# A change to a kernel

A Trainium2 kernel in raw Bass. Each change is traced through the code before it is run; then its result is given, and at the end why.

## The inputs

From the reference program:

~~~python
D_MODEL = 2048
BATCH = 1
SEQ = 256
DEPTH = 1
N_MIXERS = 4
GROUP_WIDTH = D_MODEL // N_MIXERS
N_HEADS_GLA = 4
N_HEADS_GDN = 4
N_POOL_GROUPS = 4
N_HEADS_FOX = 4
HEAD_DIM = GROUP_WIDTH // 4
GLA_KEY_DIM = HEAD_DIM // 2
GLA_GATE_RANK = 16
GLA_GATE_TAU = 16.0
GDN_CONV = 4
POOL_WINDOWS = (2, 4, 8, 16)
POOL_GROUP_DIM = GROUP_WIDTH // N_POOL_GROUPS
CHUNK = 64
FOX_BLOCK = 128
D_FF = 256 * int(math.ceil(8 * D_MODEL / 3 / 256))
FFN_CONV = 3
EPS = 1e-6
IN_SPLITS = (
    N_HEADS_GLA * GLA_KEY_DIM,
    N_HEADS_GLA * GLA_KEY_DIM,
    GROUP_WIDTH,
    GROUP_WIDTH,
    GLA_GATE_RANK,
    3 * GROUP_WIDTH,
    GROUP_WIDTH,
    N_HEADS_GDN,
    N_HEADS_GDN,
    GROUP_WIDTH,
    GROUP_WIDTH,
    GROUP_WIDTH,
    GROUP_WIDTH,
    N_HEADS_FOX,
)
IN_WIDTH = sum(IN_SPLITS)
SPLIT_IDX = tuple(sum(IN_SPLITS[:i + 1]) for i in range(len(IN_SPLITS) - 1))
HEAD_DIM_2 = 64
NSA_HEADS = 16
NSA_KV_HEADS = 2
NSA_HPG = NSA_HEADS // NSA_KV_HEADS
NEG = -1e30
def setup_inputs(seed=0):
    out = dict(first_inputs(seed))
    for name, value in second_inputs(seed + 1).items():
        if name != "x":
            out[name + "_2"] = value
    return out
def setup_inputs(seed=0):
    import zlib
    import numpy as np
    out = dict(_drawn_inputs(seed))
    spreads = {}
    factors = {'gla_w_lr': 3.4,
     'gla_b_lr': 8.0,
     'gla_norm': 4.491,
     'gdn_a_log': 6.163,
     'gdn_norm': 5.134,
     'pool_scale': 3.726,
     'fox_f_bias': 116.848,
     'ffn_conv_b': 8.0,
     'attn_norm_2': 7.218,
     'cmp_pos_k_2': 8.0,
     'sinks_2': 38.136,
     'ffn_norm_2': 41.7,
     'final_norm_2': 22.082,
     'cmp_pos_v_2': 8.0}
    for name, (base, spread) in spreads.items():
        noise = np.random.default_rng([zlib.crc32(name.encode()), seed]).standard_normal(out[name].shape)
        drawn = base * np.exp(spread * noise) if base else spread * noise
        out[name] = jnp.asarray(drawn.astype(out[name].dtype))
    for name, factor in factors.items():
        out[name] = (out[name] * factor).astype(out[name].dtype)
    return out
~~~

## The kernel

This version passes the check below. Parts that the changes do not touch are left out, as marked.

~~~python
from contextlib import ExitStack
import concourse.bass as bass
import numpy as np
from concourse import mybir
ALU = mybir.AluOpType
ACT = mybir.ActivationFunctionType
F32 = mybir.dt.float32
I32 = mybir.dt.int32
U32 = mybir.dt.uint32
X_AXIS = mybir.AxisListType.X
P = 128
T = 256
NT = T // P
D = 2048
KT = D // P
# ... lines 16 to 41 left out
VEC = {
# ... lines 43 to 48 left out
VROWS = (120, 120, 120, 48)
LEVELS = (1, 2, 4, 8, 16, 32)
def tables():
# ... lines 52 to 55 left out
    cols["ident"] = np.eye(P)
# ... lines 57 to 63 left out
        cols[f"level{n}"] = (i[:, None] // (2 * n) == i[None, :] // (2 * n)) & (i[:, None] // n % 2 == 0) & (i[None, :] // n % 2 == 1)
    cols["level1_t"] = cols["level1"].T
    row, col = i[:, None] % CH, np.arange(CH)[None, :]
    cols["gla_mask"] = (row <= col) & (row // SUB == col // SUB)
    spread = np.zeros((P, P + SUB))
    spread[:CH, SUB - 1:CH:SUB] = 1
    spread[CH:, CH + SUB - 1:P:SUB] = 1
    cols["spread"] = spread
    inv = np.array([[1.0 / min(t + 1, w) for t in range(16)] for w in WINS])
    cols["pool_inv"] = np.broadcast_to(inv.reshape(1, 64), (P, 64))
    reset = np.ones((P, T))
    reset[:, ::CH] = 0
    cols["scan_reset"] = reset
    dist = 255 - np.arange(384)
    f = np.float32
    large = 16 + (np.log(np.maximum(dist, 1).astype(f) / f(16)) / f(np.log(2048 / 16)) * f(16)).astype(np.int32)
    bucket = np.where(dist < 16, dist, np.minimum(large, 31))
    hot = np.zeros((P, 384))
    for m in range(256):
        hot[bucket[m], m] = 1
    cols["bucket"] = hot
    neg = np.zeros((P, 384))
    neg[:, dist < 0] = -BIG
    neg[16:32, dist >= 128] = -BIG
    cols["bias_neg"] = neg
    t = i[:, None] + P * np.arange(NT)[None, :]
    cols["cmp_valid"] = t >= 31
    cols["iota16"] = np.broadcast_to(np.arange(16.0), (P, 16))
    at, off = {}, 0
    for name, c in cols.items():
        at[name] = (off, c.shape[1])
        off += c.shape[1]
    return at, np.concatenate([np.asarray(c, np.float32) for c in cols.values()], axis=1)
TAB_AT, TAB = tables()
STEPS = {
    "fox_vec": (("fox_lf", 1), ("fox_cum_out", 1), ("fox_logit", 4), ("fox_max", 1), ("fox_p", 2)),
    "gla_vec": (("gla_z_out", 1), ("gla_b", 1), ("gla_kd", 1), ("gla_ke", 1)),
    "gla_act": (("gla_eb", 1), ("gla_ekd", 1)),
    "gdn_pe": (("qk_sum", 1), ("gdn_cum", 1), ("gdn_rows", 1), ("gdn_kk", 1), ("k_turned", 1), ("v_turned", 1), ("inv_turned", 1)),
    "gdn_act": (("gdn_beta", 1), ("gdn_alog", 1), ("conv0", 1), ("conv_silu", 1), ("qk_sq", 1), ("qk_ln", 1), ("qk_root", 1), ("gdn_ecum", 1),
# ... lines 104 to 110 stand in the diff
STEPS |= {f"reuse{s}": ((name, n), (f"free{s}", 0)) for s, (name, n) in enumerate((
    ("pair_diff", 4), ("pair_exp", 4), ("pair_q", 4), ("pair_used", 4), ("inv_off", 5), ("inv_x", 10), ("inv_x_out", 10), ("inv_delta", 10)))}
STEPS |= {"reuse8": (("inv_new", 10), ("weights", 0))}
STEP_OF = {name: (shared, sum(n for _, n in steps[:j])) for shared, steps in STEPS.items() for j, (name, _) in enumerate(steps)}
class Chain:
    def __init__(self, eng, at, own):
        self.eng, self.at, self.own, self.n, self.turn = eng, at, own, {}, None
    def __call__(self, ins, name=None, wait=True):
        name = name or self.own
        ins.then_inc(self.at(name, 0)[0], 1)
        self.n[name] = self.n.get(name, 0) + 1
        if wait:
            turn = self.turn * self.per[name] if self.turn is not None and self.per[name] != 1 else self.turn
            self.eng.wait_ge(*self.at(name, self.n[name] if self.turn is None else turn + self.n[name]))
    def begin(self, i, **per):
        self.per, self.turn, self.before = per, i, dict(self.n)
    def end(self, turns):
        for name, n in self.n.items():
            passed = n - self.before.get(name, 0)
            assert passed == self.per.get(name, 0), (name, passed)
            self.n[name] = n + (turns - 1) * passed
        self.turn = None
def build(nc, a, out, scratch, shifted):
    ctx = ExitStack()
    sb = lambda n, s, d=F32: ctx.enter_context(nc.sbuf_tensor(n, s, d))
    sems = {}
    def sem(name):
        name = STEP_OF[name][0] if name in STEP_OF else name
        if name not in sems:
            sems[name] = ctx.enter_context(nc.semaphore(name))
        return sems[name]
    def at(name, n):
        return sem(name), n + STEP_OF[name][1] if name in STEP_OF else n
    tab = sb("tab", [P, TAB.shape[1]])
    tb = lambda name, w=None: tab[:, TAB_AT[name][0]:TAB_AT[name][0] + (w or TAB_AT[name][1])]
    ident = tb("ident")
    ones = tb("ones")
    vrows = sb("vrows", [P, 4, P])
    vcols = sb("vcols", [P, 4, P])
    vc = lambda name, k=0, n=1: vcols[:, VEC[name][0], VEC[name][1] + k:VEC[name][1] + k + n]
# ... lines 151 to 153 left out
    hT = sb("hT", [P, KT, T])
# ... lines 155 to 162 left out
    ps = ctx.enter_context(nc.psum_tensor("ps", [P, 8, NB], F32))
# ... lines 164 to 180 left out
    pool = carve(hT[:].rearrange("p k t -> p (k t)"), {"u": (4, T + 16), "w": (4, T + 16), "w2": (4, T + 16), "pw": (4, P), "w_lr": (1, T)})
# ... lines 182 to 189 left out
    flat_hT = hT[:].rearrange("p k t -> p (k t)")
# ... lines 191 to 215 left out
    gdn |= carve(hT[:].rearrange("p k t -> p (k t)"), {"k_end": (2, 8, P), "k_w": (8, P), "v_b": (8, P)})
# ... lines 217 to 231 left out
    hst = carve(vrows[:].rearrange("p a b -> p (a b)"), {
# ... lines 233 to 257 left out
    out_gain = hT[:].rearrange("p k t -> p (k t)")[:, 0:D]
    row_slots = [flat_proj[:, D * s:D * (s + 1)] for s in range(4)] + [arena[:, 4608 + D * s:4608 + D * (s + 1)] for s in range(4)]
    ROWS = len(row_slots)
    row_in = lambda n: at(f"row{n % ROWS}", 16 * (n // ROWS + 1))
    row_free = lambda n: at(f"free{n % ROWS}", n // ROWS + 2)
    at_u, pick_u, part_u = (peer[n].bitcast(U32) for n in ("at_u", "pick_u", "part_u"))
    expert = peer["expert"].bitcast(I32)
    block = ctx.enter_context(nc.Block())
    @block.sync
    def _(sp):
        def load(name, dst, src):
            sp.dma_start(dst, src).then_inc(sem(name), 16)
        load("c_in", c_col[:], a["c"].rearrange("(p k) -> p k", k=KT))
        load("x_in", x[:], a["x"].rearrange("(t p) d -> p t d", p=P))
        load("tab_in", tab[:], a["tab"])
        load("tab_in", rel[:], a["rel_bias_2"])
        def slot_load(view, u, s, first, cols, w, turn=0):
            if not first:
                sp.wait_ge(*at("unit_used", turn + (u + s - SLOTS + 1)))
            sp.dma_start(ring[:, s, :, 0:w], view[:, KS * s:KS * (s + 1), cols]).then_inc(sem(f"slot{s}"), 16)
        for name, (tile, r0, n) in VEC.items():
            src = {"norm_mix": "norm_mix", "norm_ffn": "norm_ffn", "attn_norm": "attn_norm_2", "ffn_norm2": "ffn_norm_2",
                   "gdn_conv": "gdn_conv", "gla_b": "gla_b_lr", "gla_norm": "gla_norm", "gdn_norm": "gdn_norm",
                   "pool_scale": "pool_scale", "conv01": "ffn_conv_w", "pos_k": "cmp_pos_k_2", "pos_v": "cmp_pos_v_2",
                   "conv2": "ffn_conv_w", "conv_b": "ffn_conv_b", "b_mod1": "b_mod", "b_mod2": "b_mod", "norm_final": "norm_final"}[name]
            skip = {"conv2": 88, "b_mod2": 48}.get(name, 0)
            load("rows_in", vrows[r0:r0 + n, tile, :], a[src].rearrange("(r c) -> r c", c=P)[skip:skip + n, :])
        for j, (src, n) in enumerate((("fox_f_bias", 4), ("gdn_dt_bias", 4), ("gdn_a_log", 4), ("sinks_2", 16))):
            load("small_in", small[:, 4 * j:4 * j + n], a[src].partition_broadcast(P))
        def stream(view, blk, n, tail, col0=0):
            with sp.Fori(0, n) as i:
                for s in range(SLOTS):
                    slot_load(view, blk * SLOTS, s, False, bass.ds(i * NB + col0, NB), NB, i * SLOTS)
            if tail:
                for s in range(SLOTS):
                    slot_load(view, (blk + n) * SLOTS, s, False, slice(n * NB + col0, n * NB + col0 + tail), tail)
        def first_load(q, b):
            if q:
                sp.wait_ge(*at("unit_used", SLOTS * (q - 1) + b + 1))
            sp.dma_start(ring[:, b, :, 0:FIRST], w1v["w_in"][:, KS * q:KS * (q + 1), FIRST * b:FIRST * (b + 1)]).then_inc(sem(f"slot{b}"), 16)
        def in2_loads(first, end):
            for b in range(first, end):
# ... lines 300 to 306 stand in the diff
        for g in range(2):
            load("gate_bias_in", gates[0:1, g, :], a["b_mod"].rearrange("(g n) -> g n", n=D)[2 + 3 * g:3 + 3 * g, :])
        sp.wait_ge(*at("bias_rows", 1))
        sp.dma_start(scratch, bias_rows).then_inc(sem("bias_saved"), 16)
        for q in range(1, SLOTS):
            for b in range(SLOTS):
                first_load(q, b)
        stream(w1v["w_in"], BLK["in1"] + SLOTS, 7, W1 - SLOTS * FIRST - 7 * NB, SLOTS * FIRST)
        sp.wait_ge(*at("unit_used", SLOTS * BLK["out1"]))
        load("mixer_w_in", w_lr, a["gla_w_lr"])
        load("mixer_w_in", pool["pw"], a["pool_w"].rearrange("g c d -> c g d"))
        def out1_load(u):
            b, part = OUT1[u]
            if u >= SLOTS:
                sp.wait_ge(*at("unit_used", SLOTS * BLK["out1"] + u - SLOTS + 1))
            sp.dma_start(ring[:, u % SLOTS, :, :], w1v["w_out"][:, KS * part:KS * (part + 1), NB * b:NB * (b + 1)]).then_inc(sem(f"slot{u % SLOTS}"), 16)
        for u in range(SLOTS):
            out1_load(u)
        sp.wait_ge(*at("fox_out", 4))
        for half in range(2):
            for c in range(4):
                load("gla_v_in", gla["v"][CH * half:CH * (half + 1), c, :],
                     proj[CH * (c % 2):CH * (c % 2 + 1), c // 2, GLA_V:GLA_V + 512])
        sp.wait_ge(*at("bias_saved", 16))
        sp.dma_start(shifted, bass.AP(scratch.tensor, 0, [[384, 32], [0, P], [1, 384]])).then_inc(sem("bias_saved"), 16)
        for u in range(SLOTS, len(OUT1)):
            out1_load(u)
        sp.wait_ge(*at("x_done", 1))
        load("norm_in", gates[:, 0, :], a["norm_final"].partition_broadcast(P))
        with sp.Fori(0, 11) as i:
            for m, name in enumerate(("ffn_w_gate", "ffn_w_up")):
                for s in range(SLOTS):
                    slot_load(w1v[name], (BLK["up"] + m) * SLOTS, s, False, bass.ds(i * NB, NB), NB, i * (2 * SLOTS))
        wd = a["ffn_w_down"].rearrange("(j s p) n -> p j s n", s=SLOTS, p=P)
        with sp.Fori(0, DOWN) as i:
            for s in range(SLOTS):
                sp.wait_ge(*at("unit_used", i * SLOTS + (BLK["down"] * SLOTS + s - SLOTS + 1)))
                sp.dma_start(ring[:, s, :, :], wd[:, bass.ds(i, 1), s, :].rearrange("p o (k n) -> p (o k) n", n=NB)).then_inc(sem(f"slot{s}"), 16)
        in2_loads(0, 2)
        sp.wait_ge(*at("x_done", 5))
        for m, name in enumerate(("cmp_w1_k_2", "cmp_w1_v_2")):
            load("cmp_w_in", hyb["w1"][:, m], a[name].rearrange("(j p) n -> p j n", p=P))
        for m, name in enumerate(("cmp_w2_k_2", "cmp_w2_v_2")):
            for c in range(2):
                load("cmp_w_in", hst["w2"][:, m, DK * c:DK * (c + 1)], a[name])
        sp.wait_ge(*at("bias_saved", 32))
        load("bias_in", hyb["bias"], bass.AP(shifted.tensor, P - 1, [[383, P], [P * 384, 32], [1, T]]))
        in2_loads(2, 7)
        sp.wait_ge(*at("x_done", 6))
# ... lines 356 to 358 left out
        sp.wait_ge(*at("unit_used", SLOTS * (BLK["wq"] + 4)))
        load("norm_in", out_gain, a["final_norm_2"].partition_broadcast(P))
        for t in range(NT):
            for half in range(2):
                cols = slice(D // 2 * half, D // 2 * (half + 1))
                sp.wait_ge(*at("out_row", 2 * t + half + 1))
                sp.dma_start(out[0, P * t:P * (t + 1), cols], x[:, t, cols]).then_inc(sem("out_saved"), 16)
        sp.wait_ge(*at("out_saved", 64))
    @block.gpsimd
    def _(pool_eng):
# ... lines 369 to 373 left out
        for j in range(4, MOD_UNITS):
            pool_eng.wait_ge(*at("mod_used", j - 3))
            mod_load(slice(0, MB), j)
        with pool_eng.Fori(1, 10) as i:
            for j in range(MOD_UNITS):
                pool_eng.wait_ge(*at("mod_used", i * MOD_UNITS + (j - 3)))
# ... lines 380 to 395 left out
        for g, win in enumerate(WINS):
# ... lines 397 to 403 left out
        for n in range(2):
            for j in range(MOD_UNITS):
                if n or j >= 4:
                    pool_eng.wait_ge(*at("mod_used", MOD_EARLY + n * MOD_UNITS + j - 3))
                pool_eng.dma_start(mod["late"][:, j % 4], w_mod[:, 2 * j:2 * j + 2, (10 + n) * MB:(11 + n) * MB]).then_inc(sem(f"mod_slot{j % 4}"), 16)
        def q_in(i, past):
            for k, col in enumerate((QA, QB)):
# ... lines 411 to 446 left out
    def _(act):
# ... lines 448 to 450 left out
        act.activation(c_col[:], c_col[:], ACT.Silu).then_inc(sem("cond"), 1)
        def norm(n, scaled=True):
            for t in range(NT):
                act.activation(xs[:, t], x[:, t], ACT.Square, accum_out=stat[:, t:t + 1]).then_inc(sem("squares"), 1)
            act.wait_ge(*at("mean_sq", n + 1))
            act.activation(stat[:, 4:6], stat[:, 2:4], ACT.Sqrt).then_inc(sem("root"), 1)
            if not scaled:
                return
            act.wait_ge(*at("squares", 2 * n + 2))
            act.wait_ge(*at("rstd", n + 1))
            act.activation(xs[:, 1], x[:, 1], ACT.Copy, scale=stat[:, 7:8]).then_inc(sem("xs_act"), 1)
        def norm_cols(n, scale, shift):
            for g in range(0, 8, 2):
                act.wait_ge(*at("hT_turned", n * 8 + g + 1))
                for k in range(2):
                    f = 2 * g + k
                    ins = act.activation(hT[:, f, :], ps[:, g % 4, T * k:T * (k + 1)], ACT.Identity, scale=scale[:, f:f + 1],
                                         bias=shift[:, f:f + 1] if shift is not None else 0.0)
                ins.then_inc(sem("hT_act"), 1)
        def raw_cols(n, g, bank, scale):
            act.wait_ge(*at("hT_turned", 16 + 4 * (n - 2) + g + 1))
            for k in range(KS):
                f = KS * g + k
                ins = act.activation(hT[:, f, :], ps[:, bank + k // 2, T * (k % 2):T * (k % 2 + 1)], ACT.Copy, scale=scale[:, f:f + 1])
            ins.then_inc(sem("hT_act"), 1)
        def evac(blk, n, dst, tail, tiles=1, col0=0, scale=None):
            def one(turn, cols, b, w):
                act.wait_ge(*at("unit_used", turn + SLOTS * (blk + b + 1)))
                pair = 2 * (b % 2)
                if scale is None:
                    ins = act.copy(dst[:, 0:tiles, cols], ps[:, pair:pair + tiles, 0:w])
                else:
                    ins = act.activation(dst[:, 0, cols], ps[:, pair, 0:w], ACT.Copy, scale=scale)
                ins.then_inc(sem("evac_act"), 1)
            with act.Fori(0, n // 2) as i:
                for b in range(2):
                    one(i * (2 * SLOTS), bass.ds(i * (2 * NB) + b * NB + col0, NB), b, NB)
            if n % 2:
                one(0, slice((n - 1) * NB + col0, n * NB + col0), n - 1, NB)
            if tail:
# ... lines 491 to 503 stand in the diff
                ins = act.activation(hT[:, f, :], hT[:, f, :], ACT.Identity, scale=mod_col[:, 16 + f:17 + f], bias=mod_col[:, f:f + 1])
            ins.then_inc(sem("hT_act"), 1)
        for b in range(SLOTS):
            act.wait_ge(*at("unit_used", SLOTS * (SLOTS - 1) + b + 1))
            act.copy(proj[:, :, FIRST * b:FIRST * (b + 1)], ps[:, 2 * b:2 * b + 2, 0:FIRST]).then_inc(sem("evac_act"), 1)
        evac(BLK["in1"] + SLOTS, 7, proj, W1 - SLOTS * FIRST - 7 * NB, tiles=2, col0=SLOTS * FIRST)
        def taken(g):
            act.wait_ge(*at("turned", g + 1))
            return ps[:, g % (4 if g < GDN_T else 2), :]
        act_turn = lambda ins: ins.then_inc(sem("turn_act"), 1)
        def log1p_exp(n, e, out):
            act.wait_ge(*at("abs_z", n + 1))
            link(act.activation(e, e, ACT.Exp, scale=-1.0), "exp_z")
            link(act.activation(out, e, ACT.Ln, bias=1.0), "ln_z")
        act.wait_ge(*at("mod_used", MOD_EARLY))
        for j in range(2):
            act_turn(act.activation(fox["q"][:, 2 * j:2 * j + 2, :], taken(FOX_T + j).rearrange("p (h t) -> p h t", h=2), ACT.Copy, scale=HD ** -0.5))
        log1p_exp(0, fox["e"], fox["l"])
        act.wait_ge(*at("fox_max", 1))
        fm, fs = fox["max"][:, 0, :], fox["sum"][:, 0, :]
        for h in range(4):
            for t in range(NT):
                part = fox["logit"][:, h, (0, P)[t]:(P, 3 * P)[t]]
                act.activation(part, part, ACT.Exp, bias=fm[:, 4 * t + h:4 * t + h + 1], accum_out=fs[:, 4 * t + h:4 * t + h + 1])\
                   .then_inc(sem("fox_exp"), 1)
        for h in range(4):
            act.wait_ge(*at("fox_pT", h + 1))
            act.copy(fox["pT"][:, h, :], ps[:, 5 + h % 2, 0:384]).then_inc(sem("fox_pT_out"), 1)
        for g in range(4):
            act.wait_ge(*at("pool_y", 1))
            act.activation(yT[:, 8 + g, :], ps[:, 5 + g // 2, T * (g % 2):T * (g % 2 + 1)], ACT.Copy, scale=vc("pool_scale", g))\
               .then_inc(sem("pool_out"), 1)
        act.wait_ge(*at("fox_out", 4))
        act.wait_ge(*at("fox_pT_out", 4))
        act_turn(act.activation(gla["q"], taken(GLA_T).rearrange("p (h t) -> p h t", h=2), ACT.Copy, scale=DK ** -0.5))
        for j in range(2):
            act_turn(act.activation(gla["gate"][:, 2 * j:2 * j + 2, :], taken(GLA_T + 2 + j).rearrange("p (h t) -> p h t", h=2), ACT.Silu))
        log1p_exp(1, gla["e"], gla["e"])
        act.wait_ge(*at("gla_b", 1))
        act.activation(gla["z"], gla["b"], ACT.Exp).then_inc(sem("gla_eb"), 1)
# ... lines 544 to 548 left out
        for n in range(4):
            act.wait_ge(*at("pair_diff", n + 1))
            act.activation(pair_buf(n), pair_buf(n), ACT.Exp).then_inc(sem("pair_exp"), 1)
            if n == 1:
                for b in range(2):
                    act.wait_ge(*at("ke_turned", b + 1))
                    act.copy(gla["ke_tok"][0:CH, 4 * b:4 * b + 4, :], ps[0:CH, 5 + b, :].rearrange("p (n d) -> p n d", d=P)).then_inc(sem("ke_tok"), 1)
# ... lines 556 to 576 left out
        for q in range(2):
            act.wait_ge(*at("gate_sum", q + 1))
            act.copy(gate_pairs[:, q], ps[:, 4 + 2 * q:6 + 2 * q, :]).then_inc(sem("gate_out"), 1)
# ... lines 580 to 605 left out
        act.copy(flat("inv")[:, 0:NB], ps[:, 4, :])
        act.copy(flat("inv")[:, NB:2 * NB], ps[:, 5, :]).then_inc(sem("inv_out"), 1)
        for lv in range(1, len(LEVELS)):
            for j in range(2):
                act.wait_ge(*at("inv_x", 2 * lv - 1 + j))
                act.copy(flat("X")[:, NB * j:NB * (j + 1)], ps[:, 4 + j, :]).then_inc(sem("inv_x_out"), 1)
        act.wait_ge(*at("gdn_w", 1))
        act.copy(flat("wT")[:, 0:NB], ps[:, 6, :])
        act.copy(flat("wT")[:, NB:2 * NB], ps[:, 7, :]).then_inc(sem("gdn_w_out"), 1)
        head_norm(1, gdn["sq"].rearrange("p a b -> p (a b)")[:, 0:1024])
        def residual_evac(blk, ev, turned=None):
            for i in range(4):
# ... lines 618 to 620 left out
                act.copy(ffn["y"][:, 0, :], ps[:, 2 * (i % 2), :]).then_inc(sem("evac_act"), 1)
# ... lines 622 to 640 left out
        for q in range(2, 4):
            act.wait_ge(*at("gate_sum", q + 1))
            act.copy(gate_pairs[:, q], ps[:, 2 * q - 4:2 * q - 2, :]).then_inc(sem("gate_out"), 1)
        act.wait_ge(*at("up_free", 12))
        for j in range(2):
            act.copy(ffn["act"][:, j], act_store[:, 4 * j:4 * j + 4, :]).then_inc(sem("staged"), 1)
        with act.Fori(2, DOWN - 1, 2) as i:
            for par in range(2):
                act.wait_ge(*at("unit_used", i * SLOTS + SLOTS * (BLK["down"] - 1 + par)))
                act.copy(ffn["act"][:, par], act_store[:, bass.ds(i * 4 + 4 * par, 4), :]).then_inc(sem("staged"), 1)
        act.wait_ge(*at("unit_used", SLOTS * (BLK["down"] + DOWN - 2)))
        act.copy(ffn["act"][:, 0], act_store[:, 4 * (DOWN - 1):4 * DOWN, :]).then_inc(sem("staged"), 1)
# ... lines 653 to 691 left out
        def turned_out(i, past, u, more):
# ... lines 693 to 699 left out
            act.copy(hyb["pT"][0:r, u % 2, 0:n, :], ps[0:r, 4 + u % 2, 0:P * n].rearrange("p (a b) -> p a b", b=P)).then_inc(sem("att_pT"), 1)
# ... lines 701 to 708 left out
        def attended(i, past, k, u):
            act.wait_ge(*at("att_pv", at_unit(i, past, u + 2)))
            act.copy(yT[:, bass.ds(i + (past + 8 * k), 1), :], ps[:, 6 + k, 0:T].unsqueeze(1)).then_inc(sem("att_out"), 1)
# ... lines 712 to 736 left out
                cols = slice(D // 2 * half, D // 2 * (half + 1))
                act.wait_ge(*at("x_done", 8 + 2 * t + half))
                act.activation(xs[:, t, cols], x[:, t, cols], ACT.Square, accum_out=stat[:, 2 * half + t:2 * half + t + 1]).then_inc(sem("squares"), 1)
            act.wait_ge(*at("mean_sq", 6 + t))
            act.activation(stat[:, 4 + t:5 + t], stat[:, 2 + t:3 + t], ACT.Sqrt, scale=1.0 / D, bias=stat[:, 30:31]).then_inc(sem("root"), 1)
        def take_head(h):
            if h % 2:
                act.wait_ge(*at("unit_used", SLOTS * (BLK["wq"] + h // 2 + 1)))
            else:
                act.wait_ge(*at("wq_even", h // 2 + 1))
            pair = 4 + 2 * (h % 2)
            act.copy(peer["q"][:, h % 2], ps[:, pair:pair + 2, 0:T]).then_inc(sem("wq_out"), 1)
            act.wait_ge(*at("keys_scored", h + 1))
            if h == 0:
                act.wait_ge(*at("xs_scaled", 1))
            scored = ps[:, pair:pair + 2, T:2 * T].rearrange("p t (s n) -> p t s n", s=2)
            act.activation(peer["score"][:, h], scored[:, 0], ACT.Copy, scale=stat[:, 6:7]).then_inc(sem("score_out"), 1)
            act.activation(later[:, 2 * h:2 * h + 2, :], scored[:, 1], ACT.Copy, scale=stat[:, 7:8]).then_inc(sem("later_out"), 1)
        take_head(0)
        take_head(1)
        best_exp(0)
        for h in range(2, EARLY):
            take_head(h)
        best_exp(1)
        for g in range(GS):
            act.wait_ge(*at("h_done", g + 1))
            h = peer["h"][:, 0, TOP * g:TOP * (g + 1)]
            act.activation(h, h, ACT.Gelu_apprx_tanh).then_inc(sem("h_gelu"), 1)
            act.wait_ge(*at("weights", g + 1))
            if g:
                act.wait_ge(*v_added(g - 1))
            for j, r in enumerate(by_pe(g)):
                act.activation(diag[:, j, :], ident, ACT.Copy, scale=peer["weight"][:, 0, TOP * g + r:TOP * g + r + 1]).then_inc(sem("diag_out"), 1)
            if g == HEADS + 1:
                last_norm(0)
            if g + 2 < GS:
                best_exp(g + 2)
            if EARLY + g < HEADS:
                take_head(EARLY + g)
        act.activation(stat[:, 12:13], stat[:, 30:31], ACT.Sqrt)
        last_norm(1)
# ... lines 778 to 787 stand in the diff
            pe.wait_ge(*at("mod_used", used))
            for j in range(n):
                ins = pe.matmul(dst[:, j:j + 1], flat_acc[:, P * (first + j):P * (first + j + 1)], ones[:, 0:1], start=fresh, stop=True, skip_group_check=True)
            ins.then_inc(sem("mod_sum"), 1)
        def norm_turn(n):
            pe.wait_ge(*at("xs_vec", n + 1))
            pe.wait_ge(*at("xs_act", n + 1))
            for g in range(8):
                if g >= 4:
                    pe.wait_ge(sem("hT_vec" if g % 2 else "hT_act"), n * 4 + (g - 4) // 2 + 1)
                for k in range(2):
                    for t in range(NT):
                        f = 2 * g + k
                        ins = pe.transpose(ps[:, g % 4, (NT * k + t) * P:(NT * k + t + 1) * P], xs[:, t, P * f:P * (f + 1)], ident)
                ins.then_inc(sem("hT_turned"), 1)
            pe.wait_ge(*at("hT_act", n * 4 + 4))
            pe.wait_ge(*at("hT_vec", n * 4 + 4))
        def raw_turn(n, g, bank):
            for k in range(KS):
                for t in range(NT):
                    f = KS * g + k
                    ins = pe.transpose(ps[:, bank + k // 2, T * (k % 2) + P * t:T * (k % 2) + P * (t + 1)], x[:, t, P * f:P * (f + 1)], ident)
            ins.then_inc(sem("hT_turned"), 1)
        def project(lhs, blk, ev, n, tail, by_vec=True, begin=None):
            def one(i, step, b, w, between=None):
                pe.wait_ge(*at("evac_act", i * step + (ev + b + 1)))
                if by_vec:
                    pe.wait_ge(*at("evac_vec", i * step + (ev + b + 1)))
                for s in range(SLOTS):
                    if between:
                        between(b, s)
                    pe.wait_ge(sem(f"slot{s}"), i * (16 * step) + 16 * (blk + b + 1))
                    for k in range(KS):
                        for t in range(NT):
                            ins = pe.matmul(ps[:, 2 * (b % 2) + t, 0:w], lhs[:, KS * s + k, P * t:P * (t + 1)], ring[:, s, k, 0:w],
                                            start=(s == 0 and k == 0), stop=(s == SLOTS - 1 and k == KS - 1))
                    ins.then_inc(sem("unit_used"), 1)
            alone = 0
            if begin:
                alone, between = begin
                for b in range(alone):
                    one(0, 0, b, NB, between)
            if alone < n - n % 2:
                with pe.Fori(alone // 2, n // 2) as i:
                    one(i, 2, 0, NB)
                    one(i, 2, 1, NB)
            if n % 2:
                one(0, 0, n - 1, NB)
            if tail:
                one(0, 0, n, tail)
        pe.wait_ge(*at("xs_vec", 1))
        pe.wait_ge(*at("xs_act", 1))
        for g in range(8):
            if g >= 4:
                pe.wait_ge(*at("hT_raw", g - 3))
            for k in range(2):
                for t in range(NT):
# ... lines 845 to 850 stand in the diff
        for q in range(SLOTS):
            mod_sums((q + 1) * MOD_UNITS, 8 * q, 8, ps[:, 7, FIRST + 8 * q:FIRST + 8 * q + 8], q == 0)
            pe.wait_ge(*at("hT_act", q + 1))
            pe.wait_ge(*at("hT_vec", q + 1))
            for b in range(SLOTS):
                pe.wait_ge(sem(f"slot{b}"), 16 * (q + 1))
                for k in range(KS):
                    for t in range(NT):
                        ins = pe.matmul(ps[:, 2 * b + t, 0:FIRST], hT[:, KS * q + k, P * t:P * (t + 1)], ring[:, b, k, 0:FIRST],
                                        start=(q == 0 and k == 0), stop=(q == SLOTS - 1 and k == KS - 1), skip_group_check=True)
                ins.then_inc(sem("unit_used"), 1)
        project(hT, BLK["in1"] + SLOTS, EVB["in1"] + SLOTS, 7, W1 - SLOTS * FIRST - 7 * NB, by_vec=False)
        def turn(g, banks=4):
            col, w, tiles, _ = TURNS[g]
            if g >= 4:
                pe.wait_ge(*turn_taken(g - banks))
            for k in range(tiles):
                for t in range(NT):
                    ins = pe.transpose(ps[0:w, g % banks, (NT * k + t) * P:(NT * k + t + 1) * P],
                                       proj[:, t, col + w * k:col + w * (k + 1)], ident)
            ins.then_inc(sem("turned"), 1)
        pe.wait_ge(*at("evac_act", EVB["out1"] + 2))
        pe.wait_ge(*at("evac_vec", EVB["out1"] + 2))
        for g in range(FOX_T, GLA_T):
            turn(g)
        pe.wait_ge(*at("fox_lf", 1))
        lf = fox["z"][:, 0, :]
        pe.matmul(ps[:, 4, 0:8], tb("tri"), lf, start=True, stop=False, skip_group_check=True)
        pe.matmul(ps[:, 4, 4:8], ones, lf[:, 0:4], start=False, stop=True, skip_group_check=True).then_inc(sem("fox_cum"), 1)
        pe.wait_ge(*at("fox_cum_out", 1))
        for h in range(4):
            for t in range(NT):
                ins = pe.transpose(ps[:, 5 + h // 2, (NT * (h % 2) + t) * P:(NT * (h % 2) + t + 1) * P],
                                   fox["cum"][:, 0, 4 * t + h:4 * t + h + 1].to_broadcast([P, P]), ident)
        ins.then_inc(sem("fox_rows"), 1)
        for g in range(FOX_T, POOL_T):
            pe.wait_ge(*turn_taken(g))
        for h in range(4):
            bank = (4, 7)[h % 2]
            if h >= 2:
# ... lines 891 to 905 left out
        for h in range(4):
            if h >= 2:
                pe.wait_ge(*at("fox_pT_out", h - 1))
            for j in range(3):
                ins = pe.transpose(ps[:, 5 + h % 2, P * j:P * (j + 1)], fox["logit"][:, h, P * j:P * (j + 1)], ident)
# ... lines 911 to 930 left out
        def out1_unit(u, bank, start=False, stop=False):
# ... lines 932 to 941 left out
        for c in range(4):
            for g in range(2):
                ins = pe.transpose(ps[0:CH, 5 + c // 2, P * (2 * (c % 2) + g):P * (2 * (c % 2) + g + 1)], gla["ke"][:, g, CH * c:CH * (c + 1)], ident)
# ... lines 945 to 996 left out
        for q in range(2):
            for j in range(2):
                ins = pe.matmul(ps[:, 4 + 2 * q + j, :], ones, gate_pairs[:, q, j], start=True, stop=True)
            ins.then_inc(sem("gate_sum"), 1)
# ... lines 1001 to 1019 left out
        for i, name in enumerate(("cum", "beta")):
            for n in range(8):
                ins = pe.transpose(ps[:, 2 + 2 * i + n // 4, P * (n % 4):P * (n % 4 + 1)], gsm(name)[:, n:n + 1].to_broadcast([P, P]), ident)
# ... lines 1023 to 1032 left out
        for n in range(8):
            ins = pe.transpose(ps[:, n // 4, P * (n % 4):P * (n % 4 + 1)], gdn["conv"][:, 4 + n % 4, tok(n)], ident)
        ins.then_inc(sem("k_turned"), 1)
        for n in range(8):
            ins = pe.transpose(ps[:, 2 + n // 4, P * (n % 4):P * (n % 4 + 1)], gdn["conv"][:, 8 + n % 4, tok(n)], ident)
        ins.then_inc(sem("v_turned"), 1)
        pe.wait_ge(*at("invT_out", 1))
        for n in range(8):
            ins = pe.transpose(ps[:, 4 + n // 4, P * (n % 4):P * (n % 4 + 1)], gdn["invT"][:, n, :], ident)
# ... lines 1042 to 1095 left out
        for i, (b, first, end) in enumerate(OUT1_LAST):
# ... lines 1097 to 1104 left out
        def up_group(i, last=False):
            for m, free in enumerate(("gate_free", "up_free")):
                pe.wait_ge(sem(free), i + 1)
                for s in range(SLOTS):
# ... lines 1109 to 1111 left out
                    for k in range(KS):
                        for f in range(4):
                            ins = pe.matmul(ps[:, 4 * m + f, 0:T], ring[:, s, k, P * f:P * (f + 1)], hT[:, KS * s + k, :],
                                            start=(s == 0 and k == 0), stop=(s == SLOTS - 1 and k == KS - 1))
                    ins.then_inc(sem("unit_used"), 1)
        def ffn_gate_sums():
            pe.wait_ge(*at("mod_used", MOD_EARLY + 2 * MOD_UNITS))
            pe.wait_ge(*at("gate_free", 12))
            for q in range(2, 4):
                for j in range(2):
                    ins = pe.matmul(ps[:, 2 * q + j - 4, :], ones, gate_pairs[:, q, j], start=True, stop=True)
                ins.then_inc(sem("gate_sum"), 1)
# ... lines 1124 to 1143 left out
        def turn_kv(i, bank):
            for g in range(2):
                for t in range(NT):
                    ins = pe.transpose(ps[:, bank, T * g + P * t:T * g + P * (t + 1)], kv_twice[:, 4 * i + 2 * t + g, :], ident)
            ins.then_inc(sem("kv_turned"), 1)
        def turn_q(k):
            for t in range(NT):
                ins = pe.transpose(ps[:, 4 + k, T + P * t:T + P * (t + 1)], hyb["q_in"][:, k, t, :], ident)
# ... lines 1152 to 1186 left out
        project(hT, BLK["in2"], EVB["in2"], 6, W2 - 6 * NB, begin=(6, in2_between))
# ... lines 1188 to 1207 left out
        def turn_p(i, past, u, more):
# ... lines 1209 to 1216 left out
            for h in range(2):
                for k in range(1 if br == "cmp" else t + 1):
                    n = (7, 15)[t] if br == "cmp" else P
                    q = h if br == "cmp" else (t + 1) * h + k
                    ins = pe.transpose(ps[0:n, 4 + u % 2, P * q:P * (q + 1)], hyb["p"][:, u % 4, h, P * k:P * k + n], ident)
# ... lines 1222 to 1280 left out
        def ask_head(h, more):
            if h == 1:
# ... lines 1283 to 1285 left out
                for side in range(2):
                    ins = pe.transpose(ps[:, 0, P * side:P * (side + 1)], peer["keys"][:, side, :], ident)
# ... lines 1288 to 1292 left out
            for s in range(SLOTS):
# ... lines 1294 to 1299 left out
                for k in range(KS):
                    for f in range(2):
                        col = P * (2 * (h % 2) + f)
                        ins = pe.matmul(ps[:, 4 + 2 * (h % 2) + f, 0:T], ring[:, s, k, col:col + P], hT[:, KS * s + k, :],
# ... lines 1304 to 1314 left out
        for g in range(GS):
# ... lines 1316 to 1319 left out
            for j, r in enumerate(by_pe(g)):
# ... lines 1321 to 1330 left out
    def _(vec):
# ... lines 1332 to 1335 left out
        def norm_mean(n):
            vec.wait_ge(*at("squares", 2 * n + 2))
            vec.tensor_scalar(stat[:, 2:4], stat[:, 0:2], 1.0 / D, EPS, ALU.mult, ALU.add).then_inc(sem("mean_sq"), 1)
        def norm(n, scaled=True):
            if n:
                norm_mean(n)
# ... lines 1342 to 1346 left out
        def norm_cols(n, scale, shift):
            for g in range(1, 8, 2):
                vec.wait_ge(*at("hT_turned", n * 8 + g + 1))
                for k in range(2):
                    f = 2 * g + k
                    bank = ps[:, g % 4, T * k:T * (k + 1)]
                    if shift is not None:
                        ins = vec.tensor_scalar(hT[:, f, :], bank, scale[:, f:f + 1], shift[:, f:f + 1], ALU.mult, ALU.add)
                    else:
                        ins = vec.tensor_scalar(hT[:, f, :], bank, scale[:, f:f + 1], None, ALU.mult)
                ins.then_inc(sem("hT_vec"), 1)
        def evac(blk, n, dst, tail, scale):
            def one(turn, cols, b, w):
                vec.wait_ge(*at("unit_used", turn + SLOTS * (blk + b + 1)))
                vec.tensor_scalar(dst[:, 1, cols], ps[:, 2 * (b % 2) + 1, 0:w], scale, None, ALU.mult).then_inc(sem("evac_vec"), 1)
            with vec.Fori(0, n // 2) as i:
                for b in range(2):
                    one(i * (2 * SLOTS), bass.ds(i * (2 * NB) + b * NB, NB), b, NB)
            if n % 2:
                one(0, slice((n - 1) * NB, n * NB), n - 1, NB)
            if tail:
                one(0, slice(n * NB, n * NB + tail), n, tail)
        acc = mod["acc"].rearrange("p a b -> p (a b)")
        flat_gates = gates[:].rearrange("p g n -> p (g n)")
        vec.wait_ge(*at("cond", 1))
        def mod_unit(block, j, to, fresh, ring_of, turn=0):
            vec.wait_ge(*at(f"mod_slot{j % 4}", turn + 16 * (2 * block + j // 4 + 1)))
            for r in range(2):
                w, c = mod[ring_of][:, j % 4, r], c_col[:, 2 * j + r:2 * j + r + 1]
                if fresh and j == r == 0:
                    ins = vec.tensor_scalar(to, w, c, None, ALU.mult)
                else:
                    ins = vec.scalar_tensor_tensor(out=to, in0=w, scalar=c, in1=to, op0=ALU.mult, op1=ALU.add)
                link(ins, "mod_used" if r else None)
        def mod_blocks(first, n, dst, off, fresh):
            with vec.Fori(0, n) as i:
                link.begin(i, vec_chain=MOD_UNITS, mod_used=MOD_UNITS)
                for j in range(MOD_UNITS):
                    mod_unit(first, j, dst[:, bass.ds(i * MB + off, MB)], fresh, "ring", i * 32)
            link.end(n)
        def mod_finish(n, cols, sums, bias, weight):
            vec.wait_ge(*at("mod_sum", n))
# ... lines 1389 to 1401 stand in the diff
                vec.memset(ps[:, 7, FIRST:NB], 0.0).then_inc(sem("sums_zero"), 1)
                vec.wait_ge(*at("bias_rows_ps", 1))
                link(vec.scalar_tensor_tensor(out=bias_rows, in0=ps[0:32, 6, 0:384], scalar=-1.0, in1=tb("bias_neg")[0:32, :], op0=ALU.mult, op1=ALU.subtract), "bias_rows")
            mod_finish(q + 1, two(mod_col[:, 0:32])[:, :, ks], two(ps[:, 7, FIRST + 8 * q:FIRST + 8 * q + 8]), two(vc("b_mod1", 0, 32))[:, :, ks], vc("norm_mix", KS * q, KS))
            if q == 0:
                vec.wait_ge(*at("hT_raw", 8))
            for f in range(KS * q + 2, KS * q + 4):
                ins = vec.tensor_scalar(hT[:, f, :], hT[:, f, :], mod_col[:, 16 + f:17 + f], mod_col[:, f:f + 1], ALU.mult, ALU.add)
            ins.then_inc(sem("hT_vec"), 1)
        vec.wait_ge(*at("gate_bias_in", 32))
        mod_blocks(4, 2, flat_gates, 0, False)
        mod_blocks(6, 4, acc, 0, True)
        vec.wait_ge(*at("small_in", 64))
        vec.wait_ge(*at("evac_act", EVB["out1"] + 2))
        def taken(g):
            vec.wait_ge(*at("turned", g + 1))
            return ps[:, g % (4 if g < GDN_T else 2), :]
        vec_turn = lambda ins, wait=False: link(ins, "turn_vec", wait)
        z2 = fox["z"][:, 0, :].rearrange("p (t h) -> p t h", t=NT)
        link(vec.tensor_tensor(z2, proj[:, :, FOX_F:FOX_F + 4], small[:, 0:4].unsqueeze(1).to_broadcast([P, NT, 4]), ALU.add))
        link(vec.scalar_tensor_tensor(out=fox["e"], in0=fox["z"], scalar=-1.0, in1=fox["z"], op0=ALU.mult, op1=ALU.max), "abs_z")
        for j in range(2):
            vec_turn(vec.tensor_copy(fox["k"][:, 2 * j:2 * j + 2, :], taken(FOX_T + 2 + j).rearrange("p (h t) -> p h t", h=2)))
        vec.wait_ge(*at("pool_zero", 3))
        for j in range(2):
            vec_turn(vec.tensor_copy(pool["u"][:, 2 * j:2 * j + 2, 16:T + 16], taken(POOL_T + j).rearrange("p (h t) -> p h t", h=2)))
        vec.wait_ge(*at("ln_z", 1))
        link(vec.scalar_tensor_tensor(out=fox["z"], in0=fox["z"], scalar=0.0, in1=fox["l"], op0=ALU.min, op1=ALU.subtract), "fox_lf")
        vec.wait_ge(*at("fox_cum", 1))
        link(vec.tensor_copy(fox["cum"][:, 0, :], ps[:, 4, 0:8]), "fox_cum_out")
        vec.wait_ge(*at("fox_rows", 1))
        neg2 = tb("neg_tri").unsqueeze(1).to_broadcast([P, 2, P])
        for b in range(2):
            rows = ps[:, 5 + b, :].rearrange("p (h t k) -> p h t k", h=2, t=2)
            hh = slice(2 * b, 2 * b + 2)
            vec.tensor_tensor(fox["decay"][:, hh, 0:P], rows[:, :, 0, :], neg2, ALU.add)
            vec.tensor_copy(fox["decay"][:, hh, P:2 * P], rows[:, :, 0, :])
            link(vec.tensor_tensor(fox["decay"][:, hh, 2 * P:3 * P], rows[:, :, 1, :], neg2, ALU.add))
        for h in range(4):
            bank = (4, 7)[h % 2]
            vec.wait_ge(*at("fox_score", h + 1))
# ... lines 1443 to 1622 left out
        link(vec.tensor_tensor(gdn["invT"], wide("ident"), gdn["off"], ALU.subtract), "invT_out")
# ... lines 1624 to 1724 left out
        vec.wait_ge(*at("hT_turned", 20))
# ... lines 1726 to 1731 left out
        for k, name in enumerate(("att_exp", "att_turned", "att_pT", "att_pv", "att_out")):
# ... lines 1733 to 1757 left out
        for m in range(2):
            src = ps[:, 4 + m, :].rearrange("p (g b j o) -> p (g b) j o", g=2, j=8, o=2)
            for half in range(2):
                dst = hyb["xk"][:, 4 * half + 2 * m:4 * half + 2 * m + 2, :].rearrange("p g (b j) -> p (g b) j", j=8)
                pos = vc(("pos_k", "pos_v")[m], 8 * half, 8).unsqueeze(1).to_broadcast([P, 32, 8])
                for o, r in enumerate((slice(0, DK), slice(DK, P))):
# ... lines 1764 to 1856 left out
        def choose_sums(g):
# ... lines 1858 to 1862 left out
            for s, (op, arg, f, e) in enumerate(((ALU.logical_shift_right, 4, "hi_f", "e1"), (ALU.bitwise_and, 15, "lo_f", "e2"))):
# ... lines 1864 to 1968 left out
~~~

## The check

Each version is built for the chip and then run in the instruction-level simulator with its race detector on. The run must end, and the outputs must be finite and agree with the reference within bounds. A version can fail by a data race, a semaphore race, a deadlock, NaN or inf, wrong values, a read of memory that it has not written, or a refusal by the build. The simulator fills memory that was never written with NaN and refuses most reads of bytes that still belong to an earlier tile.

## Change 1, to the kernel above

~~~diff
--- before.py
+++ after.py
@@ -104,7 +104,7 @@
                 ("gdn_erows", 1), ("gdn_dT", 1), ("gdn_fac", 1), ("k_scaled", 1), ("inv_out", 1)),
     "gdn_vec": (("gdn_g", 1), ("conv_sum", 1), ("out1_part0", 1), ("gdn_cum_out", 1), ("out1_part1", 1), ("qk_norm", 2), ("gdn_rows_out", 1), ("kb_out", 2),
                 ("gdn_diff", 1), ("gdn_bg", 1), ("attn_out", 1)),
-    "start_pe": (("vec_T", 1), ("bias_rows_ps", 1), ("mod_sum", 5), ("gate_sum", 4)),
+    "start_pe": (("bias_rows_ps", 1), ("vec_T", 1), ("mod_sum", 5), ("gate_sum", 4)),
     "start_act": (("cond", 1), ("vcols", 2), ("gate_out", 4)),
 }
 STEPS |= {f"load{s}": ((f"mod_slot{s}", 12 * 2 * 16), (f"row{s}", 0)) for s in range(4)}
@@ -300,7 +300,7 @@
                 w = min(NB, W2 - NB * IN2[b])
                 for q in range(SLOTS):
                     slot_load(w1v["w_in_2"], (BLK["in2"] + b) * SLOTS, q, False, in2_cols(b), w)
-        sp.wait_ge(*at("mod_used", 2))
+        sp.wait_ge(*at("mod_used", 6))
         for b in range(SLOTS):
             first_load(0, b)
         sp.wait_ge(*at("gates_zero", 1))
@@ -491,13 +491,13 @@
                 one(0, slice(n * NB + col0, n * NB + col0 + tail), n, tail)
         act.wait_ge(*at("x_in", 16))
         norm(0)
+        for g in range(8):
+            act.wait_ge(*at("hT_turned", g + 1))
+            act.copy(hT[:, 2 * g:2 * g + 2, :], ps[:, g % 4, :].rearrange("p (k t) -> p k t", k=2)).then_inc(sem("hT_raw"), 1)
         act.wait_ge(*at("vec_T", 1))
         turned = ps[:, 7, :].rearrange("p (a b) -> p a b", b=P)
         act.copy(vcols[:, 0:3, 0:120], turned[:, 0:3, 0:120]).then_inc(sem("vcols"), 1)
         act.copy(vcols[:, 3, 0:48], turned[:, 3, 0:48]).then_inc(sem("vcols"), 1)
-        for g in range(8):
-            act.wait_ge(*at("hT_turned", g + 1))
-            act.copy(hT[:, 2 * g:2 * g + 2, :], ps[:, g % 4, :].rearrange("p (k t) -> p k t", k=2)).then_inc(sem("hT_raw"), 1)
         for q in range(SLOTS):
             act.wait_ge(*at("mod_cols", q + 1))
             for f in range(KS * q, KS * q + 2):
@@ -778,10 +778,6 @@
     @block.tensor
     def _(pe):
         pe.wait_ge(*at("tab_in", 32))
-        pe.wait_ge(*at("rows_in", 16 * len(VEC)))
-        for j, n in enumerate(VROWS):
-            ins = pe.transpose(ps[:, 7, P * j:P * j + n], vrows[0:n, j, :], ident[0:n, 0:n])
-        ins.then_inc(sem("vec_T"), 1)
         pe.matmul(ps[0:32, 6, 0:384], rel[:], tb("bucket")[0:32, :], start=True, stop=True).then_inc(sem("bias_rows_ps"), 1)
         flat_acc = mod["acc"].rearrange("p a b -> p (a b)")
         def mod_sums(used, first, n, dst, fresh):
@@ -845,6 +841,10 @@
                     f = 2 * g + k
                     ins = pe.transpose(ps[:, g % 4, (NT * k + t) * P:(NT * k + t + 1) * P], xs[:, t, P * f:P * (f + 1)], ident)
             ins.then_inc(sem("hT_turned"), 1)
+        pe.wait_ge(*at("rows_in", 16 * len(VEC)))
+        for j, n in enumerate(VROWS):
+            ins = pe.transpose(ps[:, 7, P * j:P * j + n], vrows[0:n, j, :], ident[0:n, 0:n])
+        ins.then_inc(sem("vec_T"), 1)
         pe.wait_ge(*at("vcols", 2))
         pe.wait_ge(*at("bias_rows", 1))
         pe.wait_ge(*at("sums_zero", 1))
@@ -1389,13 +1389,12 @@
             link(vec.tensor_tensor(cols, sums, bias, ALU.add))
             link(vec.scalar_tensor_tensor(out=cols[:, 1], in0=cols[:, 1], scalar=1.0, in1=weight, op0=ALU.add, op1=ALU.mult), "mod_cols")
         two = lambda v: v.rearrange("p (g k) -> p g k", g=2)
+        norm_mean(0)
         for q in range(SLOTS):
             ks = slice(KS * q, KS * (q + 1))
             for j in range(MOD_UNITS):
                 mod_unit(q, j, acc[:, MB * q:MB * (q + 1)], True, "ring")
-                if q == 0 and j == 3:
-                    norm_mean(0)
-                if q == 0 and j == 5:
+                if q == 0 and j == 0:
                     norm(0)
             if q == 0:
                 vec.wait_ge(*at("vcols", 2))
~~~

### Trace

1. The hunks, in order.
   - `STEPS["start_pe"]`: `bias_rows_ps` becomes value 1 and `vec_T` value 2. `mod_sum` and `gate_sum` keep their offsets.
   - Sync: the wait before `first_load(0, b)` goes from `mod_used` 2 to 6. It touches `ring` and `slot0..3`.
   - Scalar: the eight `hT_raw` copies (banks 0-3 to `hT`) move ahead of the `vec_T` wait and the two `vcols` copies (bank 7).
   - Tensor, two hunks: the `rows_in` wait and four `vrows` transposes into bank 7 move from before the bias matmul (bank 6) to after the eight `xs` transpose groups.
   - Vector: `norm_mean(0)` moves ahead of the mod loop, and `norm(0)` moves from after unit 5 to after unit 0. They touch `stat` and `xs`.

2. Does the shared tensor semaphore still count in issue order? The first increment is now the bias matmul's: 0 to 1, matching `bias_rows_ps` = 0+1. The transposes give 2, matching `vec_T` = 1+1. `mod_sum` n waits for 2+n, and the first `mod_sums` follows both. All increments ride on tensor instructions, and the Trainium skill states that matmuls complete in program order. A value of 2 cannot come from another producer. The table and the code moved together.

3. Can sync's larger wait starve something? All `x_in`, `tab_in`, `rows_in` and `small_in` loads are issued before it. `mod_used` rises once per unit, on r = 1. The ring feeding the units is loaded by gpsimd: its visible loads for j = 4, 5 wait for `mod_used` 1, 2, with four earlier loads in omitted lines. Vector reaches 6 inside q = 0, before its `vcols` wait, provided `norm(0)` ends. No q = 0 unit needs `ring` or `slot` data. The wait is only stricter, so nothing is released earlier.

4. Does `norm_mean(0)` at the head block vector? It waits for `squares` 2. Scalar issues these after `cond` and `x_in` 16, with no visible wait on vector work in between. Vector then increments `mean_sq`, scalar takes Sqrt into `stat[:, 4:6]` and raises `root`. Vector meanwhile runs unit 0, whose slot load has no visible dependency on later units, then enters `norm(0)`. Its body is in omitted lines, but `norm(0)` skips `norm_mean` because n is 0, so `mean_sq` is raised once. Scalar's `rstd` wait is met by `norm(0)`. No printed wait closes a cycle.

5. Do early `xs` writes by vector collide with scalar's squares? Both squares finished before `norm_mean(0)` passed `squares` 2, and that wait now stands earlier on vector. Scalar's own `xs[:, 1]` write waits for `squares` and `rstd`. The tensor reads wait for `xs_vec` 1 and `xs_act` 1. Closed.

6. Transpose trips. g = 0..3 fill banks 0..3. g = 4 waits for `hT_raw` 1, g = 5 for 2, g = 7 for 4. Would scalar supply them? Had its `vec_T` wait remained first, this would lock: `vec_T` now follows g = 7. The copy loop now precedes that wait, so copy 0 follows `hT_turned` 1, and copy 7 follows `hT_turned` 8. Then tensor waits for `rows_in`, already issued by sync, and raises `vec_T`. Scalar makes both `vcols` copies: `start_act` goes 1 to 3, exactly `vcols` 2. No cycle.

7. Bank 7: transposes write it, scalar reads after `vec_T`, vector's memset follows `vcols` 2, and tensor's sums follow `vcols`, `bias_rows` and `sums_zero`. Bank 6: the matmul writes, vector reads after `bias_rows_ps` 1, and tensor's q = 0 products wait for `bias_rows`. No two engines meet in either bank.

8. Is `hT` still complete before scalar's affine reads? At q = 0, f = 0, 1 come from copy 0. Tensor saw `hT_raw` 4 before raising `mod_sum` 1, and `mod_cols` 1 carries that to scalar. At q = 1, f = 4, 5 come from copy 2, covered likewise. At q = 2, f = 8, 9 come from copy 4: vector passed `vec.wait_ge(*at("hT_raw", 8))` in q = 0, before `mod_cols` 3. q = 3 has the same cover. Vector's own updates stand behind that wait too. The first products into banks 0-3 need `hT_vec` 1, hence all eight copies done.

9. Are the `vcols` readers covered? Vector reads `b_mod1` and `norm_mix` in `mod_finish` after `vcols` 2. The bias matmul's operands, `rel` and `tab`, are behind `tab_in` 32, and it needed nothing from `rows_in`. Transposes read `vrows` behind the full `rows_in` count and `ident` behind `tab_in`. No unwritten read appears.

10. The riskiest change is the scalar and tensor reorder around `vec_T`. It is closed by the `hT_raw` loop standing before `act.wait_ge(*at("vec_T", 1))` together with the swapped `start_pe` entries. Omitted carve and norm lines leave a small residue. The forecast is that the version passes.

Verdict before the run: it passes the check (chance of passing: 91 in 100).

### Result

The version passed the check. It also gave the right result on a Trainium2 chip.

## Why change 1 passed

A near version failed with a data race:

~~~text
PsumBankConflict: PSUM bank conflict (core 0): Activation READ(ps) and the earlier PE WRITE(ps) both use PSUM bank 7, partitions 0-31, and nothing orders them: the earlier instruction is PE instruction #36 and engine Activation is only synchronized with PE instructions through #33.
Prior Instruction I-3907 :  PE Matmult out=[dt.float32@ps_set+3840:[[4096, 128], [1, 120]]] in=[dt.float32@tab_set:[[3106, 120], [1, 120]], dt.float32@vrows_set+256:[[512, 120], [1, 128]]] start_tensor_calc=True stop_tensor_calc=True is_transpose=True tile_size=(128, 128) tile_position=(0, 0) 
[cut]
~~~

From that version to this one:

~~~diff
--- before.py
+++ after.py
@@ -105,5 +105,5 @@
     "gdn_vec": (("gdn_g", 1), ("conv_sum", 1), ("out1_part0", 1), ("gdn_cum_out", 1), ("out1_part1", 1), ("qk_norm", 2), ("gdn_rows_out", 1), ("kb_out", 2),
                 ("gdn_diff", 1), ("gdn_bg", 1), ("attn_out", 1)),
-    "start_pe": (("vec_T", 1), ("bias_rows_ps", 1), ("mod_sum", 5), ("gate_sum", 4)),
+    "start_pe": (("bias_rows_ps", 1), ("vec_T", 1), ("mod_sum", 5), ("gate_sum", 4)),
     "start_act": (("cond", 1), ("vcols", 2), ("gate_out", 4)),
 }
~~~

The easiest place to break is the shared `start_pe` semaphore. Tensor now issues the bias matmul first and the `vrows` transposes after the eight `xs` groups. The line `"start_pe": (("bias_rows_ps", 1), ("vec_T", 1), ...` gives the matmul value 1 and the transposes value 2, so `act.wait_ge(*at("vec_T", 1))` opens only when bank 7 is complete.

The near version differs only in that table line. There `vec_T` meant value 1, which the bias matmul already supplies, so Scalar could start its `vcols` copies while the transposes wrote bank 7.

The message fits. One matmul plus 32 `xs` transposes make 33 PE instructions, all covered by `hT_turned` 8, if waits are not counted. The unordered #36 is the third `vrows` transpose: its output offset 3840 is 7 × 512 + 256, and its input offset is `vrows` + 256.

The rule comes from the code (`at` adds the table offset) and from the skill page on PSUM, which forbids two engines in one bank and quadrant at once; the message reports that conflict.

The other half is deadlock safety: Scalar's `hT_raw` copies stand before its `vec_T` wait, so Tensor's waits for `hT_raw` 1 to 4 can be met.

The trace in hindsight. The forecast was right. Step 2 decided it, by matching the new issue order to the swapped table values; step 7 applied it to bank 7, and step 6 excluded the lock through the order of Scalar's copies. Steps 3 and 4 rested partly on left-out lines: the first four mod loads and the rest of Vector's `norm` after its `norm_mean` call. The pass settles the doubt about a hang there.

To carry over. When producers that share one counted semaphore change issue order, check that the offset table lists them in the new order. Check too that each consumer's waits do not stand ahead of work the producer needs first.
